# A change to a kernel

A Trainium2 kernel in raw Bass. Each change is traced through the code before it is run; then its result is given, and at the end why.

## The inputs

From the reference program:

~~~python
D_MODEL = 1024
BATCH = 1
SEQ = 256
DEPTH = 2
N_HEADS = 16
HEAD_DIM = D_MODEL // N_HEADS
D_FF = 4 * D_MODEL
N_A_LAYERS = DEPTH // 2
N_B_LAYERS = DEPTH - N_A_LAYERS
MOBA_BLOCK = 256
MOBA_TOPK = 3
MOBA_Q_CHUNK = 16
FOX_Q_BLOCK = 128
RMS_EPS = 1e-6
NEG_INF = -1e30
DEPTH_2 = 1
EXPAND = 2
D_MIX = EXPAND * D_MODEL
D_SSD = D_MIX // 2
D_MLA = D_MIX - D_SSD
SSD_HEAD_DIM = 64
SSD_HEADS = D_SSD // SSD_HEAD_DIM
SSD_GROUPS = 2
SSD_HPG = SSD_HEADS // SSD_GROUPS
SSD_STATE = 128
CONV_WIDTH = 4
CHUNK = 128
MLA_HEADS = 8
QK_NOPE = 64
QK_ROPE = 32
QK_DIM = QK_NOPE + QK_ROPE
V_HEAD = D_MLA // MLA_HEADS
Q_LORA = 384
KV_LORA = 256
ROPE_THETA = 10000.0
Q_BLOCK = 128
D_FF_2 = 2816
N_MOD = 9
EPS = 1e-6
D_CONV = D_SSD + 2 * SSD_GROUPS * SSD_STATE
IN_WIDTHS = (D_SSD, D_SSD, SSD_GROUPS * SSD_STATE, SSD_GROUPS * SSD_STATE,
             SSD_HEADS, Q_LORA, KV_LORA, QK_ROPE)
D_IN_PROJ = sum(IN_WIDTHS)
IN_SPLITS = tuple(int(v) for v in np.cumsum(IN_WIDTHS)[:-1])
def setup_inputs(seed=0):
    out = dict(first_inputs(seed))
    for name, value in second_inputs(seed + 1).items():
        if name != "x":
            out[name + "_2"] = value
    return out
def setup_inputs(seed=0):
    import zlib
    import numpy as np
    out = dict(_drawn_inputs(seed))
    spreads = {}
    factors = {'attn_norm': 8.0,
     'kv_norm': 8.0,
     'mlp_norm': 3.275,
     'final_norm': 2.708,
     'conv_b_2': 7.442,
     'd_skip_2': 7.442,
     'ssd_norm_w_2': 3.302,
     'q_norm_w_2': 8.0,
     'kv_norm_w_2': 3.142,
     'mla_norm_w_2': 3.257,
     'norm_ffn2_2': 3.438}
    for name, (base, spread) in spreads.items():
        noise = np.random.default_rng([zlib.crc32(name.encode()), seed]).standard_normal(out[name].shape)
        drawn = base * np.exp(spread * noise) if base else spread * noise
        out[name] = __import__('jax').numpy.asarray(drawn.astype(out[name].dtype))
    for name, factor in factors.items():
        out[name] = (out[name] * factor).astype(out[name].dtype)
    return out
~~~

## The kernel

This version passes the check below. Parts that the changes do not touch are left out, as marked.

~~~python
import itertools
from contextlib import ExitStack
import numpy as np
import concourse.bass as bass
from concourse import mybir
ALU = mybir.AluOpType
ACT = mybir.ActivationFunctionType
AX_X = mybir.AxisListType.X
F32 = mybir.dt.float32
F32R = mybir.dt.float32r
I32 = mybir.dt.int32
U32 = mybir.dt.uint32
P = 128
S = 256
TT = S // P
D = 1024
CT = D // P
H = 16
# ... lines 19 to 21 left out
HM = 8
# ... lines 23 to 25 left out
VH = 128
QL = 384
KVL = 256
NEG = -1e30
EPS = 1e-6
SEG = S + P
# ... lines 32 to 49 left out
N_FFN = 3 * F2 // AW
U_TAIL = U_FFN1 + N_FFN
# ... lines 52 to 55 left out
U_OUT = U_Z + 4
U_FFN2 = U_OUT + 8
# ... lines 58 to 60 left out
CHUNK0 = {"mlp0": 0, "mlp1": CH1, "ffn1": 2 * CH1, "ffn2": 2 * CH1 + CH2}
MLP_BODY = 3
# ... lines 63 to 77 left out
PART = {"ffn1": 0, "mix": 1, "ffn2": 2, "out": 3}
# ... lines 79 to 90 left out
def build(nc, t_in, out):
    g = t_in
    with ExitStack() as ctx:
        def sb(name, shape, dt=F32):
            return ctx.enter_context(nc.sbuf_tensor(name, shape, dt))
        def sem(name):
            return ctx.enter_context(nc.semaphore(name))
# ... lines 98 to 101 left out
        xn = sb("xn", [P, TT, D])
# ... lines 103 to 105 left out
        hh = sb("hh", [P, MLP_BODY, 2, S], F32R)
        hl = sb("hl", [P, MLP_BODY, 2, S], F32R)
        work = sb("work", [P, 6 * SEG])
        stage = sb("stage", [P, 11264])
        gB = sb("gB", [P, D])
        nB = sb("nB", [P, D])
# ... lines 112 to 119 stand in the diff
        wfh = sb("wfh", [P, CT, H], F32R)
        wfl = sb("wfl", [P, CT, H], F32R)
        hb = sb("hb", [P, 4, H])
        modT = sb("modT", [P, 3, 24])
# ... lines 124 to 134 left out
        rowc = sb("rowc", [P, SEG], F32R)
        rowf = sb("rowf", [P, SEG])
        selr = sb("selr", [P, H], F32R)
        trig = sb("trig", [P, 4, 2 * TT * 16])
        posi = sb("posi", [P, TT], I32)
        afold = sb("afold", [P, (ADA0 + ADA1) * 32])
        place = sb("place", [P, 32 + 2 * 96])
# ... lines 142 to 147 stand in the diff
        pb = wflat[:, 2 * SEG:4 * SEG].rearrange("p (b n) -> p b n", b=2)
        pt = wflat[:, 4 * SEG:6 * SEG].rearrange("p (b n) -> p b n", b=2)
        pt4 = xn[:].rearrange("p t n -> p (t n)")[:, 0:4 * SEG].rearrange("p (b n) -> p b n", b=4)
        st = stage[:]
        qx = st[:, 0:4096].rearrange("p (h n) -> p h n", h=H)
        vt = st[:, 4096:6144].rearrange("p (t n) -> p t n", t=TT)
# ... lines 154 to 160 left out
        tail = st[:, 4096:4096 + TT * TAILW].rearrange("p (t n) -> p t n", t=TT)
        xs = st[:, 4096:6144].rearrange("p (t n) -> p t n", t=TT)
        vm = st[:, 6144:8192].rearrange("p (t n) -> p t n", t=TT)
        qtok = st[:, 8192:9728].rearrange("p (t n) -> p t n", t=TT)
        ktok = st[:, 9728:11264].rearrange("p (t n) -> p t n", t=TT)
        qTm = st[:, 8192:10240].rearrange("p (h n) -> p h n", h=HM)
# ... lines 167 to 173 stand in the diff
        rope = wflat[:, 1024:2048].rearrange("p (k n) -> p k n", k=4)
        rB = gB[:, 0:S]
        rdiag = wflat[:, 1024:1024 + S].rearrange("p (t n) -> p t n", t=TT)
        g_low, g_full, u_low, u_full = (st[:, 4096 + 512 * k:4608 + 512 * k] for k in range(4))
        fscr = st[:, 0:4096].rearrange("p (k n) -> p k n", k=8)
        nac = sm[:, 7, :].rearrange("p (t h) -> p t h", t=TT)
# ... lines 180 to 187 left out
        w_used = sem("w_used")
# ... lines 189 to 199 left out
        const = sem("const")
# ... lines 201 to 261 left out
        a_out = sem("a_out")
        mod_done = sem("mod_done")
# ... lines 264 to 269 stand in the diff
        sp_one = sem("sp_one")
        sp_ln = sem("sp_ln")
        lf_done = sem("lf_done")
        crow_ps = sem("crow_ps")
        row_f = sem("row_f")
        crow_hi = sem("crow_hi")
        crow_done = sem("crow_done")
# ... lines 277 to 312 left out
        dec_exp = sem("dec_exp")
        dec_m = sem("dec_m")
# ... lines 315 to 338 left out
        def bank(b, n=512):
            return ps[:, b, 0:n]
# ... lines 341 to 344 left out
        def banks(b, n):
            return ps[:].rearrange("p b n -> p (b n)")[:, 512 * b:512 * b + n]
# ... lines 347 to 358 left out
        def outer_blocks(o):
            return o.rearrange("p (k n) -> p k n", k=3)[:, 0:3:2]
# ... lines 361 to 382 left out
        def _(sp):
# ... lines 384 to 413 left out
            def swiglu(n0, k):
                gate_w, up_w, down_w = ffn[k]
                load(n0, slot(n0), gate_w[:, :, 0:AW])
                load(n0 + 1, slot(n0 + 1), up_w[:, :, 0:AW])
                for j in range(FFN_BODY):
                    ffn_step(n0, k, 0, j)
                with sp.Fori(1, (CH2 - 1) // FFN_BODY) as i:
                    for j in range(FFN_BODY):
                        ffn_step(n0, k, i, j)
                load(n0 + N_FFN - 1, slot(n0 + N_FFN - 1), down_w[:, 2 * CH2 - 2:2 * CH2, :])
# ... lines 424 to 470 left out
            sp.dma_start(nB[:], bass.AP(g["norm_final_2"].tensor, 0, [[0, P], [1, D]])).then_inc(nb_landed, 16)
            for t in range(TT):
                for v in range(t, 2):
                    cols = slice(512 * v, 512 * v + 512)
                    sp.wait_ge(out_ready, t + v + 1)
                    sp.dma_start(out[0, t * P:(t + 1) * P, cols], x[:, t, cols]).then_inc(stored, 16)
            sp.wait_ge(stored, 32 * TT)
        @block.gpsimd
        def _(pool):
            G = nc.gpsimd
            n = [0]
            def link(ins):
                n[0] += 1
                ins.then_inc(pstep, 1)
                pool.wait_ge(pstep, n[0])
            link(G.memset(ident[:], 0.0))
            link(G.memset(cum[:], 1.0))
            link(G.affine_select(out=ident[:], in_=ident[:], compare_op=ALU.not_equal, fill=1.0, base=0,
                                 pattern=[[-1, P]], channel_multiplier=1))
            G.tensor_copy(identr[:], ident[:]).then_inc(ident_done, 1)
            link(G.affine_select(out=cum[:, 0:P], in_=cum[:, 0:P], compare_op=ALU.is_ge, fill=0.0, base=0,
                                 pattern=[[1, P]], channel_multiplier=-1))
# ... lines 493 to 503 stand in the diff
            link(G.iota(kx[one], pattern=[[0, H], [1, S]], base=0, channel_multiplier=0,
                        allow_small_or_imprecise_dtypes=True))
            for h in range(H):
                slope = float(np.float32(2.0 ** (-8.0 * (h + 1) / H)))
                G.tensor_scalar(kx[one, h], kx[one, h], slope * DH ** 0.5, None, ALU.mult).then_inc(krow_done, 1)
# ... lines 509 to 513 left out
            G.tensor_tensor(place[:, 96:128], place[:, 96:128], ident[:, 96:128], ALU.add).then_inc(place_done, 1)
            pool.wait_ge(cact_done, 1)
            def fetch(b, c, after):
                if after is not None:
                    pool.wait_ge(a_sum, after)
                pool.dma_start(aslot[:, c % ADA_RING], ada[:, c, bass.ds(b * D, D)]).then_inc(a_landed[c % ADA_RING], 16)
# ... lines 520 to 526 left out
            fetch_part(0, ADA0)
            pool.wait_ge(row_f, 1)
# ... lines 529 to 534 stand in the diff
            done = [0]
            def split(n, s, size=UNIT):
                act.wait_ge(w_landed[s], landed(n, s))
                if not isinstance(n, int) or n >= RING:
                    act.wait_ge(w_used, used(n))
                A.activation(whi[:, s, 0:size], raw[:, s, 0:size], ACT.Copy).then_inc(w_hi, 1)
# ... lines 541 to 554 left out
            def up_split(n):
                s, half = slot(n), UNIT // 2
                act.wait_ge(w_landed[s], landed(n, s))
                act.wait_ge(w_used, used(n))
                A.activation(whi[:, s, 0:half], raw[:, s, 0:half], ACT.Copy).then_inc(up_hi, 1)
                A.activation(whi[:, s, half:UNIT], raw[:, s, half:UNIT], ACT.Copy).then_inc(w_hi, 1)
                done[0] += 1
            def square(j):
                for t in range(TT):
# ... lines 564 to 567 left out
                    A.activation(xn[:, t], x[:, t], ACT.Square, accum_out=sums[:, t:t + 1]).then_inc(sq_done, 1)
            def gained(stage_name, dst, gain, shift=None, npairs=4, bank_of=TBANK, ntiles=CT, first=0):
                for j in range(first, npairs):
# ... lines 571 to 574 left out
                    for q in range(n):
# ... lines 576 to 580 left out
                        else:
                            if j >= 2 and q == 0:
                                act.wait_ge(in_ready, PAIR0[stage_name] + j - 1)
                            ins = A.activation(tmp2[:, j % 2, q * S + n0:(q + 1) * S], src, ACT.Identity, scale=gain(c),
                                               bias=shift(c))
                            if c == 0 and stage_name in TILE:
                                ins.then_inc(tile_hi, 1)
                    ins.then_inc(in_hi, 1)
            def scale_rows(idx):
# ... lines 590 to 596 stand in the diff
                    cols = slice(512 * v, 512 * v + 512)
                    act.wait_ge(x_part, 4 * b + 2 * t + v + 1)
                    ins = A.activation(fscr[:, 2 * t + v] if b == 0 else xn[:, t, cols], x[:, t, cols], ACT.Square, scale=D ** -0.5,
# ... lines 600 to 616 left out
            def part_square(b, t, v):
                cols = slice(512 * v, 512 * v + 512)
# ... lines 619 to 621 left out
            def part_norm(b, ahead=None):
                root_table()
                for t in range(TT):
# ... lines 625 to 633 left out
                    cols = slice(512 * t, D)
                    A.activation(xn[:, t, cols], (xn if b == 0 else x)[:, t, cols], ACT.Copy,
                                 scale=newt[:, 2, t:t + 1]).then_inc(xn_act, 1)
            def plain(h0, j, dst):
                act.wait_ge(pv_done, h0 + 4 * (j + 1))
                A.activation(dst, by_c(bank(4 + j % 2)), ACT.Copy).then_inc(in_hi, 1)
# ... lines 640 to 648 left out
            def p_copy(hg, h):
# ... lines 650 to 652 left out
                A.activation(pt[:, h % 2], bank(2 + h % 2, SEG), ACT.Copy).then_inc(p_copied, 1)
            def w_copy(hg, h):
# ... lines 655 to 657 left out
                A.activation(pt4[:, h % 4], bank(2 + h % 2, SEG), ACT.Copy).then_inc(p_copied, 1)
# ... lines 659 to 664 left out
            def conv_tap0(u):
                act.wait_ge(w_used, U_X[u] + 1)
# ... lines 667 to 740 left out
            def swiglu(n0, c0):
                k0 = 0 if n0 == U_FFN1 else CH2 - 2
                def body(i):
                    for j in range(FFN_BODY):
                        n = n0 + 3 * j + 2
                        n_at = lambda q: n + q + 3 * FFN_BODY * i if isinstance(i, int) else (n + q, i)
                        split(n_at(0), slot(n))
                        if isinstance(i, int) and i == 0 and j == 0:
                            chunk(c0, n0 + 2, 4, True, 0)
                        else:
                            gated_chunk(i * FFN_BODY + (c0 + j), i * FFN_BODY + (k0 + j), i * (3 * FFN_BODY) + (n0 + 3 * j), j)
                        for q in (1, 2):
                            split(n_at(q), slot(n + q))
                body(0)
                if n0 == U_FFN1:
                    body(1)
                    act.wait_ge(ang_done, 1)
                    A.activation(trig[:, 3], trig[:, 2], ACT.Sin).then_inc(trig_done, 1)
                with act.Fori(2 if n0 == U_FFN1 else 1, (CH2 - 1) // FFN_BODY) as i:
                    body(i)
                done[0] = n0 + N_FFN - 1
                splits(n0 + N_FFN - 1)
                chunk(c0 + CH2 - 1, n0 + 3 * (CH2 - 1) + 1, 6, True, 0)
# ... lines 764 to 827 left out
            act.wait_ge(w_used, TOK_END[2])
            A.activation(tail[:, 0], banks(0, TAILW), ACT.Copy).then_inc(tail_act, 1)
# ... lines 830 to 838 left out
            A.activation(sm[:, 2], sm[:, 1], ACT.Exp).then_inc(sp_exp, 1)
            A.activation(aexp[:], hb[:, 2], ACT.Exp).then_inc(al_exp, 1)
# ... lines 841 to 853 left out
            act.wait_ge(w_used, U_UQ + 2)
            A.activation(qtok[:, 0], banks(0, 768), ACT.Copy).then_inc(mq_tok, 1)
# ... lines 856 to 871 left out
            A.activation(xs[:, 0], banks(0, D), ACT.Copy).then_inc(xs_tok, 1)
            conv_silu(5)
            splits(U_Z + 3)
            act.wait_ge(w_used, U_Z + 2)
# ... lines 876 to 882 left out
            for k, (lo, hi) in enumerate(O_PARTS):
                if k:
                    act.wait_ge(mla_sq, k)
                for t in range(TT):
                    act.wait_ge(o_ready, 2 * k + t + 1)
                    ins = A.activation(sq_scratch[:, t, 0:(hi - lo) * VH], xn[:, t, lo * VH:hi * VH], ACT.Square,
# ... lines 889 to 895 stand in the diff
            for h in range(H):
                act.wait_ge(row_ps, h + 1)
                if h >= 2:
# ... lines 899 to 905 stand in the diff
            act.wait_ge(z_raw, 2)
            A.activation(z[:, :, 512:D], z[:, :, 512:D], ACT.Silu).then_inc(z_done, 1)
            for t in range(TT):
                act.wait_ge(y_ready, t + 1)
                for gr in range(2):
# ... lines 911 to 925 left out
            act.wait_ge(r_part, 2 * PART["out"] + 2)
            act.wait_ge(pre_out, 1)
            A.activation(x[:, 1, 0:512], hr, ACT.Copy, scale=newt[:, 2, 1:2]).then_inc(out_act, 1)
# ... lines 929 to 931 left out
        def _(dve):
# ... lines 933 to 935 left out
            def link(ins):
                n[0] += 1
                ins.then_inc(dstep, 1)
                dve.wait_ge(dstep, n[0])
            def split(u, s, size=UNIT):
# ... lines 941 to 944 left out
                V.tensor_tensor(wlo[:, s, 0:size], raw[:, s, 0:size], whi[:, s, 0:size].bitcast(F32),
                                ALU.subtract).then_inc(w_lo, 1)
# ... lines 947 to 950 left out
            def up_split(u, k):
                s, half = slot(u), UNIT // 2
                dve.wait_ge(up_hi, k)
                V.tensor_tensor(wlo[:, s, 0:half], raw[:, s, 0:half], whi[:, s, 0:half].bitcast(F32),
                                ALU.subtract).then_inc(up_lo, 1)
                dve.wait_ge(w_hi, u + 1)
                V.tensor_tensor(wlo[:, s, half:UNIT], raw[:, s, half:UNIT], whi[:, s, half:UNIT].bitcast(F32),
                                ALU.subtract).then_inc(w_lo, 1)
# ... lines 959 to 1022 left out
            def plain(stage_name, j, hi, lo):
                dve.wait_ge(in_hi, PAIR0[stage_name] + j + 1)
                V.tensor_tensor(lo, by_c(bank(4 + j % 2)), hi.bitcast(F32), ALU.subtract).then_inc(in_ready, 1)
            def qk_copy(n0, m):
                dve.wait_ge(w_used, n0 + QK_POS[m] + 1)
# ... lines 1028 to 1032 left out
            def tok_copy(idx, b0, dst):
                dve.wait_ge(w_used, TOK_END[idx])
                V.tensor_scalar(dst, banks(b0 + 2, dst.shape[1]), newt[:, 2, 1:2], None, ALU.mult).then_inc(tok_copied2, 1)
# ... lines 1036 to 1087 left out
            def mla_heads(h0, scale):
                for h in range(HM):
                    dve.wait_ge(scored, h0 + h + 1)
                    head_max(h0 + h, h, bank(h % 2, SEG), scale)
# ... lines 1092 to 1099 stand in the diff
            def conv_taps(u):
                dve.wait_ge(conv0, u + 1)
# ... lines 1102 to 1109 left out
            def residual_wait(idx, t):
                if t == 0:
                    dve.wait_ge(half_done, HALF0[idx] + 1)
                else:
                    dve.wait_ge(w_used, RES_END[idx])
            def part_wait(idx, t, v):
                if t == TT - 1 and v == 1:
                    dve.wait_ge(w_used, RES_END[idx])
                else:
                    dve.wait_ge(half_done, HALF0[idx] + 2 * t + v + 1)
            def residual(idx):
                for t in range(TT):
                    for v, done_ in ((0, x_half), (1, x_ready)):
                        if t == 0:
                            dve.wait_ge(half_done, HALF0[idx] + v + 1)
                        else:
                            dve.wait_ge(w_used, RES_END[idx] - 1 + v)
                        xv = x[:, t, v * 512:v * 512 + 512]
                        V.tensor_tensor(xv, xv, bank(WO_BANK[t][v]), ALU.add).then_inc(done_, 1)
# ... lines 1129 to 1150 left out
            def part_rstd(b, t):
# ... lines 1152 to 1155 left out
                if b == 0:
                    g0, g1 = (sums[:, 4 + 2 * t + v:5 + 2 * t + v] for v in range(2))
# ... lines 1158 to 1173 left out
            def gained_parts(idx, k):
                dve.wait_ge(nb_landed, 16)
                for t in range(TT):
                    for v in range(2):
                        cols = slice(v * 512, v * 512 + 512)
# ... lines 1179 to 1182 left out
                        V.tensor_tensor(xn[:, t, cols], x[:, t, cols], nB[:, cols], ALU.mult).then_inc(xg_part, 1)
# ... lines 1184 to 1218 left out
                dve.wait_ge(rsq_done, k + 1)
            def gated_part(idx, b, t):
# ... lines 1221 to 1227 stand in the diff
                    gated_part(idx, b, t)
                    if t == 1 and b == PART["mix"]:
# ... lines 1230 to 1233 left out
            def chunk(cs, b, silu, buf):
# ... lines 1235 to 1237 left out
                if silu:
                    V.tensor_tensor(hs, hr, bank(b + 1), ALU.mult).then_inc(h_sq, 1)
# ... lines 1240 to 1243 left out
                V.tensor_tensor(flat(hl[:, buf]), hs, flat(hh[:, buf]).bitcast(F32), ALU.subtract).then_inc(h_ready, 1)
            def gated_chunk(cs, k, buf):
# ... lines 1246 to 1255 left out
                V.tensor_tensor(flat(hl[:, buf]), hs, flat(hh[:, buf]).bitcast(F32), ALU.subtract).then_inc(h_ready, 1)
# ... lines 1257 to 1277 left out
            def swiglu(n0, c0):
                k0 = 0 if n0 == U_FFN1 else CH2 - 2
                def body(i):
                    for j in range(FFN_BODY):
                        u = n0 + 3 * j + 2
                        u_at = lambda q: u + q + 3 * FFN_BODY * i if isinstance(i, int) else (u + q, i)
                        split(u_at(0), slot(u))
                        if isinstance(i, int) and i == 0 and j == 0:
                            chunk(c0, 4, True, 0)
                        else:
                            gated_chunk(i * FFN_BODY + (c0 + j), i * FFN_BODY + (k0 + j), j)
                        for q in (1, 2):
                            split(u_at(q), slot(u + q))
                body(0)
                if n0 == U_FFN1:
                    final_norm()
                    body(1)
                    angles()
                with dve.Fori(2 if n0 == U_FFN1 else 1, (CH2 - 1) // FFN_BODY) as i:
                    body(i)
                done[0] = n0 + N_FFN - 1
                splits(n0 + N_FFN - 1)
                chunk(c0 + CH2 - 1, 6, True, 0)
# ... lines 1301 to 1315 left out
            def ada_out():
                w0, n_ = COL_B["b_ada_2"], CT * (ADA0 + ADA1)
                dve.wait_ge(a_cols, 1)
                V.tensor_tensor(modT[:].rearrange("p k n -> p (k n)"), ps[:, 7, 0:n_], vB[:, w0:w0 + n_],
                                ALU.add).then_inc(a_out, 1)
                dve.wait_ge(a_out, 1)
            def modulation(k, normw):
                w0 = COL_A[normw]
                V.scalar_tensor_tensor(mgain[:, k], modT[:, k, CT:2 * CT], 1.0, vA[:, w0:w0 + CT],
                                       ALU.add, ALU.mult).then_inc(mod_done, 1)
            def gate_diag(k, dst=diag):
# ... lines 1327 to 1335 stand in the diff
                dve.wait_ge(sp_one, k)
                link(V.scalar_tensor_tensor(sm[:, 1], sm[:, 3], -1.0, sm[:, 2], ALU.add, ALU.subtract))
                link(V.reciprocal(sm[:, 6], sm[:, 3]))
                link(V.tensor_tensor(sm[:, 1], sm[:, 1], sm[:, 6], ALU.mult))
                dve.wait_ge(sp_ln, k)
# ... lines 1341 to 1347 stand in the diff
                return lambda c: vA[:, COL_A[name] + off + c:COL_A[name] + off + c + 1]
            na = COL_A["mlp_norm"]
            dve.wait_ge(rows_T, 1)
            V.tensor_copy(vA[:, 0:na], bank(1, na)).then_inc(vecs, 1)
# ... lines 1352 to 1354 left out
            V.tensor_tensor(wlo[:, 0, 0:1024], raw[:, 0, 0:1024], whi[:, 0, 0:1024].bitcast(F32),
                            ALU.subtract).then_inc(first_lo, 1)
            gained("attn0", ah, al, gcol("attn_norm"), first=2)
            dve.wait_ge(w_hi, 1)
            V.tensor_tensor(wlo[:, 0, 1024:UNIT], raw[:, 0, 1024:UNIT], whi[:, 0, 1024:UNIT].bitcast(F32),
                            ALU.subtract).then_inc(w_lo, 1)
# ... lines 1361 to 1376 left out
            V.tensor_tensor(wfl[:], wf[:], wfh[:].bitcast(F32), ALU.subtract).then_inc(wf_done, 1)
            V.tensor_tensor(selr[:], ident[:, 0:H], ident[:, 32:32 + H], ALU.add).then_inc(sel_done, 1)
            dve.wait_ge(const, 1)
# ... lines 1380 to 1394 left out
            V.tensor_tensor(rowf[0:H, 0:S], ps[0:H, 3, 0:S], rB[0:H], ALU.mult).then_inc(f_copied, 1)
# ... lines 1396 to 1401 left out
            V.scalar_tensor_tensor(sm[:, 5], sm[:, 0], 0.0, sm[:, 4], ALU.min, ALU.subtract).then_inc(lf_done, 1)
# ... lines 1403 to 1407 left out
            V.tensor_scalar(rowf[0:H, 0:S], ps[0:H, 3, 0:S], -(DH ** 0.5), None, ALU.mult).then_inc(row_f, 1)
# ... lines 1409 to 1457 left out
            V.tensor_copy(qtok[:, 1], banks(2, 768)).then_inc(mq_tok2, 1)
# ... lines 1459 to 1476 left out
            def kv_copy(half):
                dve.wait_ge(w_used, U_KV[half] + 1)
# ... lines 1479 to 1496 left out
            V.scalar_tensor_tensor(by_t(sm[:, 6]), by_t(sm[:, 5]), -1.0,
                                   aexp[:].unsqueeze(1).to_broadcast([P, TT, H]), ALU.mult, ALU.mult).then_inc(ssd_in, 1)
# ... lines 1499 to 1513 left out
            V.tensor_copy(xs[:, 1], banks(2, D)).then_inc(xs_tok2, 1)
# ... lines 1515 to 1529 left out
            for t in range(TT):
                ins = V.tensor_tensor(by_head(xs[:, t]), by_head(xs[:, t]),
                                hb[:, 3].unsqueeze(2).to_broadcast([P, H, DH]), ALU.mult)
            link(ins)
# ... lines 1534 to 1541 stand in the diff
            dve.wait_ge(mla_sq, 3)
            link(V.tensor_tensor(sums[:, 0:2], sums[:, 0:2], sums[:, 4:6], ALU.add))
            r = rstd(2, D, r_ready)
            V.tensor_scalar(xn[:, 0], xn[:, 0], r[:, 0:1], None, ALU.mult).then_inc(mla_done, 1)
# ... lines 1546 to 1557 stand in the diff
                return V.tensor_tensor(xs[:, t, cols], xs[:, t, cols], z[:, t, cols], ALU.mult)
            for h in range(H):
# ... lines 1560 to 1566 stand in the diff
                    if h == 10:
                        dve.wait_ge(z_done, 1)
# ... lines 1569 to 1576 left out
            for t in range(TT):
                for gr in range(2):
                    half = xs[:, t, 512 * gr:512 * gr + 512]
                    ins = V.tensor_scalar(half, half, r[:, 2 * t + gr:2 * t + gr + 1], None, ALU.mult)
                ins.then_inc(y_ready, 1)
            splits(U_OUT + 4)
# ... lines 1583 to 1593 stand in the diff
                if t == 1:
                    dve.wait_ge(x_part, 4 * PART["out"] + 3)
                    V.tensor_tensor(hr, x[:, 1, 0:512], nB[:, 0:512], ALU.mult).then_inc(pre_out, 1)
                part_rstd(PART["out"], t)
                for v in range(t, 2):
                    cols = slice(v * 512, v * 512 + 512)
# ... lines 1600 to 1602 left out
        def _(pe):
# ... lines 1604 to 1609 left out
            def a_unit(n, s, b, xh, xl, stage_name=None):
# ... lines 1611 to 1626 left out
                ins.then_inc(w_used, 1)
            def entry_unit(n, s, b, xh, xl, stage_name, tile=None, within=None):
# ... lines 1629 to 1643 left out
                ins.then_inc(w_used, 1)
            def up_unit(n, s, b, k):
# ... lines 1646 to 1657 left out
                ins.then_inc(w_used, 1)
            def half_unit(n, s, b, xh, xl, m, stage_name=None):
# ... lines 1660 to 1667 left out
                if m == AW // P - 1:
                    ins.then_inc(w_used, 1)
# ... lines 1670 to 1756 left out
            def mla_heads(h0):
# ... lines 1758 to 1764 left out
                def values(h):
                    pe.wait_ge(p_copied, h0 + h + 1)
                    half, hc = divmod(h, HM // 2)
# ... lines 1768 to 1771 left out
                    cols = slice(hc * VH, (hc + 1) * VH)
# ... lines 1773 to 1796 left out
            def block_heads(n0, h0, att, stage_name, qh, ql):
# ... lines 1798 to 1812 left out
                def values(h):
# ... lines 1814 to 1823 left out
                    for o, w, v in pair:
                        T.matmul(o[:, P:S], v[1], w[:, S:SEG], start=False, stop=True).then_inc(pv_done, 1)
                def fill(h):
# ... lines 1827 to 1838 left out
                for h in range(H):
# ... lines 1840 to 1843 left out
                    else:
# ... lines 1845 to 1852 left out
                        if h == H - 1:
                            ins.then_inc(w_used, 1)
# ... lines 1855 to 1873 left out
            def ada_cols():
# ... lines 1875 to 1877 left out
                for q in range(4):
                    ins = T.matmul(ps[:, 7, 0:n_], place[:, 96 - 32 * q:224 - 32 * q], afold[:, q:4 * n_:4],
# ... lines 1880 to 1886 stand in the diff
                ins.then_inc(gate_ps, 1)
            def wo_units(n0, stage_name):
# ... lines 1889 to 1892 left out
                ins.then_inc(w_used, 1)
                for t in range(TT):
                    for v in range(2):
# ... lines 1896 to 1901 left out
                        ins.then_inc(half_done if t == 0 else w_used, 1)
# ... lines 1903 to 1932 left out
            def swiglu(n0, c0, stage_name, gates):
                def wide_unit(n, s, b):
# ... lines 1935 to 1943 left out
                    ins.then_inc(w_used, 1)
# ... lines 1945 to 1976 left out
                pe.wait_ge(gate_done, gates)
# ... lines 1978 to 1990 left out
            for m in range(3):
                if m == 2:
                    pe.wait_ge(const, 1)
# ... lines 1994 to 2020 left out
            for t in range(TT):
                ins = T.transpose(ps[:, 3, t * H:(t + 1) * H], rowf[0:H, t * P:(t + 1) * P], ident[0:H, 0:H])
            ins.then_inc(f_done, 1)
            a_unit(U_ATT1 + 2, slot(U_ATT1 + 2), QK_BANK[2], ah, al)
            for u in range(3):
# ... lines 2026 to 2032 stand in the diff
            block_heads(U_ATT1, H, 1, "o1", bh, bl)
            wo_units(U_WO1, "o1")
            raw_T(3, bank_of=O_BANK)
            mlp(U_MLP1, CHUNK0["mlp1"], "mlp1", ADA0, ADA1)
            pe.wait_ge(x_part, 4 * PART["ffn1"] + 3)
# ... lines 2038 to 2065 left out
            unit_wait(U_TAIL)
# ... lines 2067 to 2070 left out
            tail_half(1).then_inc(w_used, 1)
# ... lines 2072 to 2135 left out
            z_part(2, 1, bank(5), True, True).then_inc(w_used, 1)
# ... lines 2137 to 2140 left out
            z_part(3, 0, bank(4), False, True).then_inc(z_half, 1)
            mla_heads(2 * H)
            pe.wait_ge(ssd_in, 1)
            a = sm[:, 6].rearrange("p (t h) -> p t h", t=TT)
# ... lines 2145 to 2151 stand in the diff
                b_g, c_g = bc[:, gr], bc[:, 2 + gr]
                T.matmul(ps[:, gr, 0:S], b_g[:, 0:P], c_g, start=True, stop=True)
                ins = T.matmul(ps[:, gr, S:SEG], b_g[:, P:S], c_g[:, P:S], start=True, stop=True)
# ... lines 2155 to 2170 stand in the diff
            pe.wait_ge(row_f, 2)
            pe.wait_ge(z_raw, 2)
            transposes(xn, [(mla_done, 1), (mla_act, 1)], MLA_BANK)
            pe.wait_ge(xdt_done, 1)
            for h in range(H):
                pe.wait_ge(dec_m, h + 1)
# ... lines 2177 to 2185 stand in the diff
                T.matmul(ps[:, Y_BANK[half][0], cols], m_[:, 0:P], v[0], start=True, stop=True)
                T.matmul(ps[:, Y_BANK[half][1], cols], m_[:, P:S], v[0], start=True, stop=False)
                T.matmul(ps[:, Y_BANK[half][1], cols], m_[:, S:SEG], v[1], start=False, stop=True).then_inc(y_done, 1)
# ... lines 2189 to 2195 left out
            last_pair((U_OUT + 6, slot(U_OUT + 6), ah, al, 4), (U_OUT + 7, slot(U_OUT + 7), ah, al, 6),
                      [(in_ready, PAIR0["ssd"] + 3), (in_ready, PAIR0["ssd"] + 4)])
# ... lines 2198 to 2204 stand in the diff
        "d_skip_2", "ssd_norm_w_2", "q_norm_w_2", "w_uq_2", "kv_norm_w_2", "w_ukv_2", "mla_norm_w_2", "w_out_2",
        "norm_ffn2_2", "ffn2_w_gate_2", "ffn2_w_up_2", "ffn2_w_down_2", "norm_final_2"]
# ... lines 2207 to 2223 left out
~~~

## The check

Each version is built for the chip and then run in the instruction-level simulator with its race detector on. The run must end, and the outputs must be finite and agree with the reference within bounds. A version can fail by a data race, a semaphore race, a deadlock, NaN or inf, wrong values, a read of memory that it has not written, or a refusal by the build. The simulator fills memory that was never written with NaN and refuses most reads of bytes that still belong to an earlier tile.

## Change 1, to the kernel above

~~~diff
--- before.py
+++ after.py
@@ -112,8 +112,7 @@
         ident = sb("ident", [P, P])
         identr = sb("identr", [P, P], F32R)
         maskq = sb("maskq", [P, P], F32R)
-        maskt = sb("maskt", [P, P], F32R)
-        cum = sb("cum", [P, S])
+        cum = sb("cum", [P, SEG])
         vA = sb("vA", [P, NA])
         vB = sb("vB", [P, NB])
         wf = sb("wf", [P, CT, H])
@@ -142,6 +141,7 @@
         ps = ctx.enter_context(nc.psum_tensor("ps", [P, 8, 512], F32))
         ah, al = a2[:, :, 0], a2[:, :, 1]
         wflat = work[:]
+        g1 = hh[:, 0:2].rearrange("p k c n -> p (k c n)").bitcast(F32)
         hr = wflat[:, 0:512]
         hs = wflat[:, 512:1024]
         tb = wflat[:, 0:2 * SEG].rearrange("p (b n) -> p b n", b=2)
@@ -167,7 +167,6 @@
         kTm = [st[:, 10240:11264].rearrange("p (h n) -> p h n", h=4), gB[:].rearrange("p (h n) -> p h n", h=4)]
         cb = st[:, 8192:8192 + 2 * SEG].rearrange("p (g n) -> p g n", g=2)
         diag = st[:, 9216:10240].rearrange("p (c n) -> p c n", c=CT)
-        mix_diag = st[:, 10240:11264].rearrange("p (c n) -> p c n", c=CT)
         sq_scratch = st[:, 9216:10240].rearrange("p (t n) -> p t n", t=TT)
         bc = nB[:].rearrange("p (c n) -> p c n", c=4)
         tmp2 = wflat[:, 1024:2048].rearrange("p (b n) -> p b n", b=2)
@@ -264,6 +263,9 @@
         diag_done = sem("diag_done")
         gate_ps = sem("gate_ps")
         gate_done = sem("gate_done")
+        gate_out = sem("gate_out")
+        gate_landed = sem("gate_landed")
+        gate_row = nc.dram_tensor("gate_row", (D,), F32, kind="Internal").ap()
         f_done = sem("f_done")
         sp_in = sem("sp_in")
         sp_exp = sem("sp_exp")
@@ -493,11 +495,10 @@
             link(G.memset(work[:, 0:P], 0.0))
             link(G.affine_select(out=work[:, P:2 * P], in_=work[:, 0:P], compare_op=ALU.is_ge, fill=NEG, base=0,
                                  pattern=[[-1, P]], channel_multiplier=1))
-            link(G.affine_select(out=work[:, 2 * P:3 * P], in_=work[:, 0:P], compare_op=ALU.is_ge, fill=NEG, base=0,
+            link(G.affine_select(out=cum[:, S:SEG], in_=cum[:, S:SEG], compare_op=ALU.is_ge, fill=0.0, base=0,
                                  pattern=[[1, P]], channel_multiplier=-1))
             G.memset(rowc[:].bitcast(F32), 0.0)
-            G.tensor_copy(maskq[:], work[:, P:2 * P])
-            G.tensor_copy(maskt[:], work[:, 2 * P:3 * P]).then_inc(const, 1)
+            G.tensor_copy(maskq[:], work[:, P:2 * P]).then_inc(const, 1)
             one = slice(DH, DH + 1)
             pool.wait_ge(const, 1)
             link(G.memset(qx[one], 1.0))
@@ -529,6 +530,12 @@
             pool.dma_start(kx[one].rearrange("p h n -> p (h n)"), rowf[0:H, 0:S]).then_inc(krow_landed, 16)
             pool.wait_ge(pv_done, 2 * H)
             fetch_part(ADA0, ADA1)
+            pool.wait_ge(a_out, 1)
+            pool.dma_start(gate_row.rearrange("(c p) -> p c", p=P), modT[:, 1, 2 * CT:3 * CT],
+                           allow_slow_non_contiguous=True).then_inc(gate_out, 16)
+            pool.wait_ge(gate_out, 16)
+            pool.wait_ge(w_used, U_TAIL)
+            pool.dma_start(g1, bass.AP(gate_row.tensor, 0, [[0, P], [1, D]])).then_inc(gate_landed, 16)
         @block.scalar
         def _(act):
             A = nc.scalar
@@ -590,7 +597,7 @@
                 act.wait_ge(r_ready, idx + 1)
                 A.activation(xn[:, 1], x[:, 1], ACT.Copy, scale=newt[:, 2, 1:2]).then_inc(xn1_done, 1)
             def gate_copy(k, factor):
-                act.wait_ge(gate_ps, k + 1)
+                act.wait_ge(gate_ps, 1 if k == 0 else 2)
                 A.activation(gB[:], banks(0, D), ACT.Copy, scale=factor).then_inc(gate_done, 1)
             def part_squares(b, t):
                 for v in range(2):
@@ -889,7 +896,7 @@
                                        accum_out=sums[:, 2 * k + t:2 * k + t + 1])
                 ins.then_inc(mla_sq, 1)
             act.wait_ge(row_f, 2)
-            A.activation(rowc[0:H], rowf[0:H], ACT.Copy).then_inc(crow_hi, 1)
+            A.activation(rowc[0:H, 0:S], rowf[0:H, 0:S], ACT.Copy).then_inc(crow_hi, 1)
             act.wait_ge(r_ready, 3)
             A.activation(xn[:, 1], xn[:, 1], ACT.Copy, scale=newt[:, 2, 1:2]).then_inc(mla_act, 1)
             act.wait_ge(ac_done, 1)
@@ -899,7 +906,7 @@
                     act.wait_ge(dec_m, h - 1)
                 b = h % 2
                 A.activation(tb[:, b, 0:S], bank(b, S), ACT.Exp, bias=nac[:, 0, h:h + 1])
-                A.activation(tb[:, b, S:SEG], ps[:, b, S:SEG], ACT.Exp, bias=nac[:, 1, h:h + 1]).then_inc(dec_exp, 1)
+                A.activation(tb[:, b, S:SEG], ps[:, b, P:S], ACT.Exp, bias=nac[:, 1, h:h + 1]).then_inc(dec_exp, 1)
                 if 1 <= h <= 4:
                     gained("mla", bh, col(vA, COL_A, "mla_norm_w_2"), first=h - 1, npairs=h, bank_of=MLA_BANK)
             splits(U_OUT + 2)
@@ -1092,8 +1099,6 @@
                     if h == 2:
                         dve.wait_ge(z_half, 1)
                         V.tensor_copy(z[:, :, 512:D], ps[:, 4:6]).then_inc(z_raw, 1)
-                    if h == 3:
-                        gate_diag(1, mix_diag)
                     if h >= HM - 2:
                         o_part(h0, *O_PARTS[h - HM + 2])
                 o_part(h0, *O_PARTS[2])
@@ -1221,7 +1226,8 @@
                 for v in range(2):
                     cols = slice(v * 512, v * 512 + 512)
                     part_wait(idx, t, v)
-                    link(V.tensor_tensor(xn[:, t, cols], gB[:, cols], bank(2 * t + v), ALU.mult))
+                    row = g1 if b == PART["ffn2"] else gB
+                    link(V.tensor_tensor(xn[:, t, cols], row[:, cols], bank(2 * t + v), ALU.mult))
                     V.tensor_tensor(x[:, t, cols], x[:, t, cols], xn[:, t, cols], ALU.add).then_inc(x_part, 1)
             def gated_parts(idx, b):
                 for t in range(TT):
@@ -1327,9 +1333,6 @@
                 V.tensor_tensor(dst, ident[:].unsqueeze(1).to_broadcast([P, CT, P]),
                                 modT[:, k, 2 * CT:3 * CT].unsqueeze(2).to_broadcast([P, CT, P]),
                                 ALU.mult).then_inc(diag_done, 1)
-            def gate_copy(k, factor):
-                dve.wait_ge(gate_ps, k + 1)
-                V.tensor_scalar(gB[:], banks(5, D), factor, None, ALU.mult).then_inc(gate_done, 1)
             def log1p(k):
                 dve.wait_ge(sp_exp, k)
                 V.tensor_scalar(sm[:, 3], sm[:, 2], 1.0, None, ALU.add).then_inc(sp_one, 1)
@@ -1341,7 +1344,8 @@
                 link(V.tensor_tensor(sm[:, 4], sm[:, 4], sm[:, 1], ALU.subtract))
             def rows_lo(k):
                 dve.wait_ge(crow_hi, k)
-                V.tensor_tensor(rowc[32:32 + H], rowf[0:H], rowc[0:H].bitcast(F32), ALU.subtract).then_inc(crow_done, 1)
+                V.tensor_tensor(rowc[32:32 + H, 0:S], rowf[0:H, 0:S], rowc[0:H, 0:S].bitcast(F32),
+                                ALU.subtract).then_inc(crow_done, 1)
             def by_t(ap):
                 return ap.rearrange("p (t n) -> p t n", t=TT)
             def gcol(name, off=0):
@@ -1534,8 +1538,7 @@
             splits(U_OUT)
             mla_heads(2 * H, QK ** -0.5)
             dve.wait_ge(ac_ps, 1)
-            V.tensor_copy(rowf[0:H, 0:S], ps[0:H, 3, 0:S])
-            V.tensor_copy(rowf[0:H, S:SEG], ps[0:H, 3, P:S]).then_inc(row_f, 1)
+            V.tensor_copy(rowf[0:H, 0:S], ps[0:H, 3, 0:S]).then_inc(row_f, 1)
             V.tensor_scalar(sm[:, 7], bank(2, TT * H), -1.0, None, ALU.mult).then_inc(ac_done, 1)
             dve.wait_ge(mla_sq, 2)
             link(V.tensor_tensor(sums[:, 0:2], sums[:, 0:2], sums[:, 2:4], ALU.add))
@@ -1546,12 +1549,11 @@
             rows_lo(1)
             dve.wait_ge(cb_ps, 1)
             for gr in range(2):
-                ins = V.tensor_copy(cb[:, gr], bank(gr, SEG))
+                ins = V.tensor_tensor(cb[:, gr], bank(gr, SEG), cum[:], ALU.mult)
             ins.then_inc(cb_done, 1)
             dve.wait_ge(w_used, U_Z + 4)
             dve.wait_ge(z_raw, 1)
             V.tensor_tensor(z[:, 1, 512:D], z[:, 1, 512:D], bank(4), ALU.add).then_inc(z_raw, 1)
-            gate_copy(1, 1.0)
             def add_half(t, v):
                 cols = slice(512 * v, 512 * v + 512)
                 link(V.tensor_tensor(xs[:, t, cols], xs[:, t, cols], bank(Y_BANK[v][t]), ALU.add))
@@ -1560,7 +1562,7 @@
                 dve.wait_ge(dec_exp, h + 1)
                 if h >= 2:
                     dve.wait_ge(y_done, h - 1)
-                V.tensor_tensor(pb[:, h % 2], tb[:, h % 2], cb[:, h // CT], ALU.mult).then_inc(dec_m, 1)
+                V.scalar_tensor_tensor(pb[:, h % 2], tb[:, h % 2], 1e30, cb[:, h // CT], ALU.min, ALU.mult).then_inc(dec_m, 1)
                 if 1 <= h <= 4:
                     gained("mla", bh, bl, gcol("mla_norm_w_2"), first=h - 1, npairs=h, bank_of=MLA_BANK)
                 if h in (10, 12):
@@ -1583,11 +1585,12 @@
             gained("ssd", ah, al, gcol("ssd_norm_w_2"))
             gate_diag(2)
             splits(U_FFN2)
+            dve.wait_ge(gate_landed, 16)
             gated_parts(5, PART["ffn2"])
             gained("ffn2", ah, al, *mod(2), bank_of=FFN_BANK)
             up_split(U_FFN2 + 1, 2)
             swiglu(U_FFN2, CHUNK0["ffn2"])
-            dve.wait_ge(gate_done, 3)
+            dve.wait_ge(gate_done, 2)
             dve.wait_ge(nb_landed, 32)
             for t in range(TT):
                 gated_part(6, PART["out"], t)
@@ -1880,7 +1883,7 @@
                                    start=(q == 0), stop=(q == 3))
                 ins.then_inc(a_cols, 1)
             def gate_rows(k, b, src=diag):
-                pe.wait_ge(diag_done, k + 1)
+                pe.wait_ge(diag_done, 1 if k == 0 else 2)
                 for q in range(2):
                     ins = T.matmul(bank(b[q]), cum[:, P:S],
                                    src[:, 4 * q:4 * q + 4].rearrange("p c n -> p (c n)"), start=True, stop=True)
@@ -2026,7 +2029,7 @@
                 if u == 2:
                     pe.wait_ge(lf_done, 1)
                     lf = sm[:, 5].rearrange("p (t h) -> p t h", t=TT)
-                    T.matmul(ps[0:H, 3, 0:S], lf[:, 0], cum[:], start=True, stop=False)
+                    T.matmul(ps[0:H, 3, 0:S], lf[:, 0], cum[:, 0:S], start=True, stop=False)
                     T.matmul(ps[0:H, 3, P:S], lf[:, 1], cum[:, 0:P], start=False, stop=True).then_inc(crow_ps, 1)
                 d_unit(U_ATT1 + U_V + u, slot(U_ATT1 + U_V + u), 4, 2, D, ah, al, 2 * u, u == 0, False)
             pe.wait_ge(krow_landed, 16)
@@ -2145,7 +2148,7 @@
             T.matmul(ps[:, 2, 0:H], cum[:, 0:P], a[:, 0], start=True, stop=True)
             T.matmul(ps[:, 2, H:2 * H], cum[:, P:S], a[:, 0], start=True, stop=False)
             T.matmul(ps[:, 2, H:2 * H], cum[:, 0:P], a[:, 1], start=False, stop=True)
-            T.matmul(ps[0:H, 3, 0:S], a[:, 0], cum[:], start=True, stop=False)
+            T.matmul(ps[0:H, 3, 0:S], a[:, 0], cum[:, 0:S], start=True, stop=False)
             T.matmul(ps[0:H, 3, P:S], a[:, 1], cum[:, 0:P], start=False, stop=True).then_inc(ac_ps, 1)
             pe.wait_ge(conv_out, 6)
             for gr in range(2):
@@ -2155,16 +2158,13 @@
             ins.then_inc(cb_ps, 1)
             pe.wait_ge(o_ready, 4)
             z_part(3, 1, bank(4), True, True).then_inc(w_used, 1)
-            gate_rows(1, (5, 6), mix_diag)
             pe.wait_ge(crow_done, 1)
             pe.wait_ge(cb_done, 1)
             pe.wait_ge(sel_done, 1)
             def decay_rows(h):
                 if h >= 2:
                     pe.wait_ge(dec_exp, h - 1)
-                o = bank(h % 2, SEG)
-                T.matmul(o, selr[:, h:h + 1].to_broadcast([P, P]), rowc[:], start=True, stop=False)
-                T.matmul(outer_blocks(o), identr[:], maskt[:].unsqueeze(1).to_broadcast([P, 2, P]), start=False,
+                T.matmul(bank(h % 2, S), selr[:, h:h + 1].to_broadcast([P, P]), rowc[:, 0:S], start=True,
                          stop=True).then_inc(row_ps, 1)
             for h in range(2):
                 decay_rows(h)
@@ -2177,9 +2177,7 @@
                 if h + 2 < H:
                     decay_rows(h + 2)
                 half, hc = divmod(h, 8)
-                if h == 0:
-                    pe.wait_ge(gate_done, 2)
-                elif hc == 0:
+                if h and hc == 0:
                     pe.wait_ge(in_ready, PAIR0["mla"] + 2)
                 cols = slice(hc * DH, (hc + 1) * DH)
                 m_, v = pb[:, h % 2], [xdt[:, t, h * DH:(h + 1) * DH] for t in range(TT)]
@@ -2198,7 +2196,7 @@
             pe.wait_ge(x_part, 4 * PART["ffn2"] + 3)
             gate_rows(2, (0, 1))
             part_T(PART["ffn2"])
-            swiglu(U_FFN2, CHUNK0["ffn2"], "ffn2", 3)
+            swiglu(U_FFN2, CHUNK0["ffn2"], "ffn2", 2)
 _INS = ["x", "attn_norm", "moba_w_qkv", "fox_w_q", "w_o", "kv_norm", "w_kv", "w_f", "b_f", "mlp_norm", "w_up",
         "w_down", "final_norm", "c_2", "positions_2", "w_ada_2", "b_ada_2", "norm_ffn1_2", "ffn1_w_gate_2",
         "ffn1_w_up_2", "ffn1_w_down_2", "norm_mix_2", "w_in_2", "conv_w_2", "conv_b_2", "dt_bias_2", "a_log_2",
~~~

### Trace

1. Hunks in order.
- `maskt` goes; `cum` grows from [P,S] to [P,SEG], that is 256 to 384 columns.
- `g1` is a 1024-float F32 view of `hh[:, 0:2]`.
- `mix_diag` (stage 10240:11264) goes.
- Semaphores `gate_out` and `gate_landed` and the DRAM tensor `gate_row` are new.
- Pool builds `cum[:, S:SEG]` in place of the `maskt` source; `const` moves to the `maskq` copy.
- Pool stores gate 1 to DRAM and broadcasts it into `g1`.
- ACT: `gate_ps` threshold 1 or 2; `rowc` copy is 0:S; the second Exp reads `ps[:, b, P:S]`.
- DVE: `gate_diag(1)` and `gate_copy` go; `gated_part` picks `g1` for "ffn2"; `rows_lo` and `rowf` narrow to S; `cb` is multiplied by `cum`; `pb` uses min 1e30 then mult; waits `gate_landed` and `gate_done, 2`.
- PE: `diag_done` is 1 or 2; `cum[:]` becomes `cum[:, 0:S]`; `gate_rows(1)` and the mask matmul go; the `gate_done, 2` wait at h=0 goes; ffn2 gates is 2.

2. Space. `maskt` held 512 bytes per partition and `cum` gains 512 bytes. `g1` is 2·2·256 = 1024 floats, exactly D, and needs no new space. The total does not change.

3. Is the new mask right? `link(G.memset(cum[:], 1.0))` now covers 384 columns. The first select keeps 1 where j − p ≥ 0 in columns 0:P. Columns P:S stay 1. The new select does the same for S:SEG with base 0 over its own pattern, so columns 256..383 are again upper triangular. The `cb` layout is `b_g[:, 0:P]` against t 0..255, then `b_g[:, P:S]` against `c_g[:, P:S]`: diagonal, full, diagonal. Tri, ones, tri is the required mask.

4. Is `cum` visible to its readers? Both selects are linked, so Pool waits for each completion. `maskq` increments `const` afterwards, and its source `work[:, P:2P]` is linked too. DVE executes `dve.wait_ge(const, 1)` long before `cb`. PE waits on `const` at m == 2. The zeroing of `rowc`, issued before the `maskq` copy, has no wait of its own. GpSimd cores may run ahead, but every core completes its own earlier share before the `maskq` share, so `const` covers it.

5. Does the decay arithmetic survive without its third segment? Row PSUM columns 0:S carry hi plus lo through `selr` rows h and 32+h. The old third segment was `rowf[0:H, S:SEG]`, a copy of `ps[0:H, 3, P:S]`, equal to row columns P:S. Exp now reads `ps[:, b, P:S]` with `nac[:, 1]` and gives the same exponents. The matmul writes 256 columns with start and stop True. Every column read is written: 0:S and P:S both lie inside.

6. What happens to the masked positions? For t < s the exponent is positive, and over up to 127 steps may exceed the fp32 limit, so `tb` can hold inf. At h=0, `pb[:, 0]` = min(`tb`, 1e30) · `cb`. Inf becomes 1e30, and `cb` there is exactly 0 since a finite product was multiplied by 0. The result is 0 and not NaN. For allowed positions the exponent is ≤ 0 up to rounding, so min leaves it alone. h=7 and h=15 use `cb[:, 0]` and `cb[:, 1]`, both masked. Any inf lives only in scratch and never meets the multiply. Whether a check objects to a transient inf in an ACT result is not shown by the printed lines; that is a residual risk.

7. Bank handover of decay rows. h=2 waits `dec_exp` ≥ 1, which sits on the second Exp of h=0. ScalarE is strict FIFO, so both reads of bank 0 are over. h=15 waits for 14, the increment of head 13, same parity. The first writes wait `cb_done`, after DVE read banks 0 and 1.

8. The removed `pe.wait_ge(gate_done, 2)` at h == 0. It guarded banks 5 and 6, read by `banks(5, D)`. That matmul and read are gone. Do older reads of those banks now lose cover? `z_raw` 1 read `ps[:, 4:6]`, and PE waits `z_raw` 2. The o_part reads lie before `mla_done` in DVE order, since `rstd` consumes their squares, and transposes wait `mla_done`. Reads of banks 2 and 3 are `sm[:, 7]` and `rowf`; ACT waits `ac_done` before Exp, which precedes `dec_m`, and PE waits `row_f` 2. `Y_BANK` itself is left out, yet each bank from 2 upward with a printed reader is covered by these.

9. Gate counting. `diag_done` gets one from gate 0 and one from `gate_diag(2)`: threshold 2. `gate_ps` runs 1, 2 and `gate_done` runs 1, 2. The final DVE wait and the ffn2 PE wait both ask 2. No third increment is left to be awaited in the printed lines. `gate_copy(2)` writes `gB` after `gate_ps` 2, itself after `x_part` 4·2+3 = 11; the gated part with b=2 no longer reads `gB`.

10. Is the right gate row used? `modT[:, 1, 2CT:3CT]` goes to DRAM element c·128 + p, since `(c p) -> p c`. The broadcast gives `g1[p, n]` = gate[n], with factor 1.0 as `gate_copy(1, 1.0)` had. `gated_parts(5, PART["ffn2"])` is the residual after the mix, whose gate was k=1. The b test selects `g1` there and `gB` at part "out".

11. DMA order. Pool waits `a_out` 1 before reading `modT`, then `gate_out` 16 before reading DRAM. As the Trainium skill's DMA page requires, the dependent DMA is issued only after the full completion count of the first. Both sides are F32, so there is no cast. The `modT` side has partitions first; the element-wise DRAM side is merely slow, and flagged. The broadcast source repeats, which is allowed; the destination names each element once.

12. Can the DMA into `hh` meet other users? It waits `w_used` ≥ U_TAIL, when units 0..U_TAIL−1, all of ffn1, have completed on PE. DVE's reading of `hh` for `hl` precedes `h_ready`, which precedes the PE reads. The first later printed writer is ffn2's chunk 0. DVE reads `g1` in `gated_parts(5)`, then issues `h_sq` in `chunk`; the lines showing the `hh` writer are partly left out, but `hs`, its source, is made by DVE afterwards. Other aliases of `hh` between are not printed.

13. Deadlock? Pool's last waits need `a_out` from DVE and w_used from PE before the tail. Neither depends on `gate_landed`, which DVE awaits only after the ssd pairs. No cycle.

14. Operand legality. `cb` has one PSUM and one SBUF input. `pb` has two SBUF inputs, both from partition 0. `rowc[32:48]` against `rowf[0:16]` starts in different quadrants only for output and one input pair, as before: inputs are `rowf[0:H]` and `rowc[0:H]`, both quadrant 0.

15. Weighing. No certain fault appears. The riskiest new access is the DMA into `g1` over `hh`, closed by `pool.wait_ge(w_used, U_TAIL)` in front and `dve.wait_ge(gate_landed, 16)` behind. The transient inf in `tb` comes next, closed for values by `ALU.min` with a zero in `cb`. The forecast is a pass, with doubt over that inf and over unseen aliases.

Verdict before the run: it passes the check (chance of passing: 75 in 100).

### Result

The version produced NaN or inf.

~~~text
NonfiniteError: dt.float32@ps_set+128:[[4096, 128], [1, 128]]_acted has 74 nonfinite elements, 0.45166015625%
~~~

## Trying a fix

Step 6 foresaw it: `ps_set+128` with 128 columns is `ps[:, 0, P:S]`, and the 74 nonfinite elements are this second Exp's output. `ALU.min` acts too late. The diagonal blocks need NEG before Exp, hence a separate third segment.

~~~diff
--- before.py
+++ after.py
@@ -907,5 +907,5 @@
                 b = h % 2
                 A.activation(tb[:, b, 0:S], bank(b, S), ACT.Exp, bias=nac[:, 0, h:h + 1])
-                A.activation(tb[:, b, S:SEG], ps[:, b, P:S], ACT.Exp, bias=nac[:, 1, h:h + 1]).then_inc(dec_exp, 1)
+                A.activation(tb[:, b, S:SEG], ps[:, b, S:SEG], ACT.Exp, bias=nac[:, 1, h:h + 1]).then_inc(dec_exp, 1)
                 if 1 <= h <= 4:
                     gained("mla", bh, col(vA, COL_A, "mla_norm_w_2"), first=h - 1, npairs=h, bank_of=MLA_BANK)
@@ -2165,6 +2165,9 @@
                 if h >= 2:
                     pe.wait_ge(dec_exp, h - 1)
-                T.matmul(bank(h % 2, S), selr[:, h:h + 1].to_broadcast([P, P]), rowc[:, 0:S], start=True,
-                         stop=True).then_inc(row_ps, 1)
+                o = bank(h % 2, SEG)
+                for lo, hi, c in ((S, SEG, P), (0, S, 0)):
+                    T.matmul(o[:, lo:hi], selr[:, h:h + 1].to_broadcast([P, P]), rowc[:, c:S], start=True, stop=False)
+                    ins = T.matmul(o[:, lo:lo + P], maskq[:], identr[:], start=False, stop=True)
+                ins.then_inc(row_ps, 1)
             for h in range(2):
                 decay_rows(h)
~~~

With `maskq` stationary and `identr` moving, the product is the transpose of `maskq`, which is the removed `maskt`. Both diagonal blocks hold NEG before Exp, so masked outputs are 0. The second `start=True` clears bits, not the finished third segment. No buffer or semaphore is added, and `row_ps` still rises once per head. The remaining risk is a later fault, likely around the `g1` alias of `hh`. Chance of passing: 82 in 100.

The patched version passed the check.

The run confirms that no nonfinite Exp output remains and that `maskq` against `identr` gives the needed mask; nothing was run on a chip. The patch cures the fault. It gives up masking only after Exp and the shared use of `ps[:, b, P:S]`, and issues four matmuls per head where the original had two. `ALU.min` with 1e30 and the product with `cum` stay, now redundant for the mask.

## Why change 1 failed

The deciding rule is the check's own text: a version fails by "NaN or inf", and the simulator applied it to the ACT result before DVE read it. Before the change, the `maskt` matmul over `outer_blocks(o)` added NEG ahead of Exp in both diagonal blocks.

By the code's arithmetic a chip's values would be unharmed if Exp gives inf and `ALU.min` then gives 1e30, since 1e30·0 is 0; this was not run.

The trace in hindsight. Step 6 went wrong at its close. It found that `tb` "can hold inf", followed it to a zero in `pb`, then said that whether a check objects to a transient inf "is not shown by the printed lines". The check's text lists "NaN or inf" among the failures without limiting it to the outputs, so the inf had to be weighed as a likely failure and not as a residual risk. The step also left the likely size of the exponent open, though the old kernel added NEG before Exp in exactly these blocks and the new `ALU.min` with 1e30 can serve only to tame such an overflow. Step 15 then ranked this inf behind the DMA into `g1` and took "closed for values" as enough.

Step 5 says that the second Exp, reading `ps[:, b, P:S]`, "gives the same exponents". That holds only at the allowed positions: the old segment S:SEG also carried NEG at the masked ones, and P:S does not.

Step 14 contradicts itself: for `rows_lo` both inputs start in quadrant 0 and only the output starts at partition 32, so no input pair differs.

The `g1` route, judged the riskiest access, stands unchanged in the patched version, which passed the check.

To carry over. When a mask moves from before an Exp to after it, bound the unmasked exponent and ask whether the activation's own result stays finite. A later min and multiply by zero can save the values while the check still rejects the intermediate inf.
